# A change to a kernel

A Trainium2 kernel in Tile. Each change is traced through the code before it is run; then its result is given, and at the end why.

## The inputs

From the reference program:

~~~python
D_MODEL = 1024
BATCH = 1
SEQ = 256
DEPTH = 2
CHUNK = 64
N_EVEN = (DEPTH + 1) // 2
N_ODD = DEPTH // 2
EPS = 1e-6
GDN_HEAD_DIM = 128
GDN_WIDTH = D_MODEL // 2
GDN_HEADS = GDN_WIDTH // GDN_HEAD_DIM
CONV_K = 4
S5_WIDTH = D_MODEL - GDN_WIDTH
S5_GROUP = 16
S5_GROUPS = S5_WIDTH // S5_GROUP
S5_STATE = 64
EVEN_IN = 4 * GDN_WIDTH + 2 * GDN_HEADS + S5_WIDTH
DIFF_HEAD_DIM = 64
DIFF_HEADS = D_MODEL // (2 * DIFF_HEAD_DIM)
DIFF_WIDTH = DIFF_HEADS * 2 * DIFF_HEAD_DIM
Q_BLOCK = 128
D_FF = ((8 * D_MODEL // 3 + 127) // 128) * 128
N_EXPERTS = 8
TOP_K = 2
kernel_name = 'hybrid_gdn_s5_diffattn_moe_adaln'
~~~

The reference program's inputs, by name, type and shape:

~~~text
x: float32 [1, 256, 1024]
c: float32 [1, 1024]
ada_w: float32 [2, 1024, 6144]
ada_b: float32 [2, 6144]
norm_mix_w: float32 [2, 1024]
norm_ffn_w: float32 [2, 1024]
even_w_in: float32 [1, 1024, 2568]
even_conv_w: float32 [1, 4, 1536]
even_a_log: float32 [1, 4]
even_dt_bias: float32 [1, 4]
even_gdn_norm_w: float32 [1, 128]
even_lam_re: float32 [1, 32, 64]
even_lam_im: float32 [1, 32, 64]
even_log_step: float32 [1, 32]
even_b_re: float32 [1, 32, 64, 16]
even_b_im: float32 [1, 32, 64, 16]
even_c_re: float32 [1, 32, 16, 64]
even_c_im: float32 [1, 32, 16, 64]
even_d_skip: float32 [1, 512]
even_glu_w: float32 [1, 512, 1024]
even_glu_b: float32 [1, 1024]
even_w_out: float32 [1, 1024, 1024]
even_ffn_w13: float32 [1, 1024, 5632]
even_ffn_w2: float32 [1, 2816, 1024]
odd_w_qkv: float32 [1, 1024, 3072]
odd_q_norm_w: float32 [1, 64]
odd_k_norm_w: float32 [1, 64]
odd_lambda_q1: float32 [1, 64]
odd_lambda_k1: float32 [1, 64]
odd_lambda_q2: float32 [1, 64]
odd_lambda_k2: float32 [1, 64]
odd_subln_w: float32 [1, 128]
odd_w_out: float32 [1, 1024, 1024]
odd_router_w: float32 [1, 1024, 8]
odd_expert_w13: float32 [1, 8, 1024, 5632]
odd_expert_w2: float32 [1, 8, 2816, 1024]
~~~

## The kernel

This version passes the check below. Parts that the changes do not touch are left out, as marked.

~~~python
import math
from contextlib import ExitStack
import numpy as np
import concourse.bass as bass
import concourse.mybir as mybir
F32 = mybir.dt.float32
F32R = mybir.dt.float32r
I32 = mybir.dt.int32
AF = mybir.ActivationFunctionType
ALU = mybir.AluOpType
AX = mybir.AxisListType
PSUM = bass.MemoryType.PSUM
P = 128
T = 256
NT = 2
D = 1024
KD = 8
F = 2816
NF = 22
# ... lines 20 to 26 left out
def _const_array():
    i = np.arange(P)
    parts = []
# ... lines 30 to 42 left out
    _CONST["persist"] = (0, sum(p.shape[1] for p in parts))
# ... lines 44 to 53 left out
    _CONST["total"] = (0, sum(p.shape[1] for p in parts))
    return np.ascontiguousarray(np.concatenate(parts, 1))
CONST = _const_array()
_I = np.arange(P)
# ... lines 58 to 67 stand in the diff
    marks = None
    def mark(self, name):
        if self.marks is not None:
            self.marks.append((self.nc.next_id(), name))
    def nm(self, s):
        self.n += 1
        return f"{s}_{self.n}"
    def ps(self, tag, name="ps"):
        return self.psum.tile([P, 512], F32, tag=tag, name=self.nm(name), bufs=4 if tag == "gd" else 2)
    def raw(self, src, shape3):
        k, n = shape3
        t = self.rawtile()
        v = t[:, : k * n].rearrange("p (k n) -> p k n", n=n)
        self.nc.sync.dma_start(v, src)
        return v
    def rawtile(self):
        pool = self.raws[self.nraw % len(self.raws)]
        self.nraw += 1
        return pool.tile([P, self.RAW], F32, tag="raw", name=self.nm("raw"))
    def split(self, src, n):
# ... lines 88 to 95 stand in the diff
            hs = h.rearrange("p (a b) -> p a b", b=src.shape[2])
            l = l.rearrange("p (a b) -> p a b", b=src.shape[2])
        act = nc.scalar.activation(hs, src, AF.Copy)
        dve = nc.vector.tensor_tensor(l, src, hs, op=ALU.subtract)
        self.lastsplit = [act.ins, dve.ins]
        return hi[:, :n], lo[:, :n]
    def debug(self, name, ap, sl=None):
        if name in self.dbg:
            d = self.dbg[name]
            self.nc.sync.dma_start(d if sl is None else sl(d), ap)
# ... lines 106 to 111 left out
    def transpose(self, out, in_):
        k = in_.shape[0]
        self.nc.tensor.transpose(out, in_, self.ident[:k, :k])
    def rsqrt(self, out, in_, scale, eps):
        nc = self.nc
        n = out.shape[1]
        t = self.sm.tile([P, 16], F32, tag="rsq", name=self.nm("rsq"), bufs=4)
        nc.gpsimd.tensor_scalar(t[:, :n], in_, scale, eps, op0=ALU.mult, op1=ALU.add)
        nc.gpsimd.tensor_tensor(out, t[:, :n], self.mhalf[:, :n], op=ALU.pow)
    def build(self, upto=99):
        tc, nc, a = self.tc, self.nc, self.a
        ctx = ExitStack()
        with ctx:
# ... lines 125 to 130 left out
            self.wp = ent(tc.tile_pool(name="wsplit", bufs=2))
# ... lines 132 to 140 left out
            self.raws = [self.rawp] * 5 + [self.rawp2] * 4
            self.wps = [self.wp] * 2 + [self.wp2] * 2
            with tc.tile_pool(name="ffn", bufs=1) as self.fp:
# ... lines 144 to 148 left out
            with tc.tile_pool(name="att", bufs=1) as self.ap_:
# ... lines 150 to 154 left out
            with tc.tile_pool(name="moe", bufs=1) as self.mp, tc.tile_pool(name="rawp3", bufs=self.R3) as rawp3:
                self.scr = self.mp
                self.raws, self.nraw = self.raws + [rawp3] * self.R3, 0
                self.moe()
    def cond(self):
        self.mark("cond")
        nc, a, cp = self.nc, self.a, self.cp
        c8 = self.prep.tile([KD, P], F32, name="c8")
        nc.scalar.dma_start(c8, a["c"].rearrange("o (k p) -> (o k) p", p=P))
        npst = _CONST["persist"][1]
# ... lines 165 to 174 stand in the diff
        nc.vector.tensor_copy(self.condr, condc.unsqueeze(2).to_broadcast([P, KD, 32]))
    def consts(self):
# ... lines 177 to 182 left out
        rA = self.prep.tile([P, P], F32, name="rowsA")
# ... lines 184 to 186 left out
        pt = self.ps("ms")
        self.transpose(pt[:, :P], rA)
        self.colA = cp.tile([P, P], F32, name="colA")
        nc.vector.tensor_copy(self.colA, pt[:, :P])
    def load_x(self):
        self.x = self.cp.tile([P, NT, D], F32, name="x")
        self.ssq = None
        for tt in range(NT):
            self.nc.sync.dma_start(self.x[:, tt, :], self.a["x"][0, tt * P:(tt + 1) * P, :])
            for n in range(4):
                self.square(tt, slice(256 * n, 256 * n + 256), 4)
    def ada(self, l, js, on_pe=True):
        prev = None
        for j in js:
            cur = (l, j) + self.ada_sums(l, j, on_pe)
# ... lines 202 to 210 stand in the diff
    def ada_sums(self, l, j, on_pe):
        self.mark(f"ada{l}_{j}")
        nc, a = self.nc, self.a
# ... lines 214 to 220 stand in the diff
                                     start=(r == 0), stop=(r == 1))
            if self.early:
                nc.vector.tensor_copy(s, pg[:, :256])
            else:
                nc.scalar.activation(s, pg[:, :256], AF.Copy)
            return s, self.c("sel32")
        with self.behind(self.later):
# ... lines 228 to 231 left out
    def ada_end(self, l, j, s, who):
        self.mark(f"ada{l}_{j}")
        nc = self.nc
        which, o = j // 4, j % 4
        pb = self.ps(self.adatag, "gvb")
        if which in (2, 5):
            key = (l, which // 3)
            if key not in self.gates:
                self.gates[key] = self.cp.tile([P, D], F32, tag="gate", name=self.nm("gate"), bufs=2)
            b = self.scr.tile([1, 256], F32, tag="adab", name=self.nm("adab"), bufs=1)
            nc.sync.dma_start(b, self.a["ada_b"][l:l + 1, 256 * j:256 * j + 256])
            nc.gpsimd.tensor_tensor(s[0:1, :], s[0:1, :], b, op=ALU.add)
            nc.tensor.matmul(pb[:, :256], who.to_broadcast([P, P]), s, start=True, stop=True)
# ... lines 245 to 257 stand in the diff
            self.ssq = self.sm.tile([P, NT, 4], F32, tag="ss", name=self.nm("ss"), bufs=2)
            self.nsq = parts
        c = cols.start * parts // D
        t = self.scr.tile([P, 256], F32, tag="sqj", name=self.nm("sqj"), bufs=1)
        self.lasts = [nc.scalar.activation(t[:, :cols.stop - cols.start], self.x[:, tt, cols], AF.Square,
                                           accum_out=self.ssq[:, tt, c:c + 1]).ins]
    def behind(self, ins):
        ctx = ExitStack()
        for i in ins:
            ctx.enter_context(self.tc.issue_after(i))
        return ctx
    def norm_scale(self):
        nc = self.nc
        tot = self.sm.tile([P, NT], F32, tag="sst", name=self.nm("sst"), bufs=2)
        self.lasts.append(nc.vector.tensor_reduce(tot, self.ssq[:, :, :self.nsq], axis=AX.X, op=ALU.add).ins)
        rs = self.sm.tile([P, NT], F32, tag="rs", name=self.nm("rs"), bufs=2)
        self.rsqrt(rs, tot, 1.0 / D, EPS)
# ... lines 275 to 277 left out
    RF = 2
    R3 = 3
# ... lines 280 to 285 stand in the diff
    def residual(self, *args, **kw):
        with self.tc.high_priority(self.HP):
            return self.residual_(*args, **kw)
    def modnorm_(self, l, which, pool, xtags, full=False, hilo=True, fpool=None, ftag="hF", fbufs=1):
# ... lines 290 to 293 left out
        if len(xtags) == 1:
            t = pool.tile([P, 4, NT, 512], F32, tag=xtags[0], name=self.nm("xn"))
            xn = [t[:, n] for n in range(2)]
        else:
            xn = [pool.tile([P, NT, 512], F32, tag=t, name=self.nm("xn")) for t in xtags]
        for n in range(2):
            half = slice(512 * n, 512 * n + 512)
            dve = nc.vector.tensor_scalar(xn[n][:, 0, :], self.x[:, 0, half], rs[:, 0:1], None, op0=ALU.mult)
            nc.scalar.activation(xn[n][:, 1, :], self.x[:, 1, half], AF.Copy, scale=rs[:, 1:2])
        self.lasts[1] = dve.ins
        hT = pool.tile([P, KD, 2, T], F32R, name=self.nm("hT"), tag="hT") if hilo else None
        hF = (fpool or pool).tile([P, KD, T], F32, name=self.nm("hF"), tag=ftag, bufs=fbufs) if full else None
        for k2 in range(0, KD, 2):
            two = slice(k2, k2 + 2)
            pt = self.ps("gd", "tr").rearrange("p (k t) -> p k t", k=2)
            f = hF[:, two, :] if full else self.scr.tile([P, 2, T], F32, tag="hf", name=self.nm("hf"), bufs=2)
# ... lines 310 to 322 left out
    def proj_T(self, out, hT, wh, wl, col, n, kd=KD, step=None):
        nc = self.nc
        for k in range(kd):
            o = k * n + col
            nc.tensor.matmul(out, wh[:, o:o + P], hT[:, k, 0, :], start=(k == 0), stop=False)
            nc.tensor.matmul(out, wh[:, o:o + P], hT[:, k, 1, :], start=False, stop=False)
            nc.tensor.matmul(out, wl[:, o:o + P], hT[:, k, 0, :], start=False, stop=(k == kd - 1))
# ... lines 330 to 335 left out
    def even_layer(self, upto, ent):
# ... lines 337 to 342 left out
        self.scr = self.ev = ev = ent(tc.tile_pool(name="even", bufs=1))
        self.tmp = ent(tc.tile_pool(name="s5tmp", bufs=self.S5B))
        self.tab = ent(tc.tile_pool(name="s5tab", bufs=2))
        self.cst2 = ev.tile([P, _CONST["total"][1] - _CONST["persist"][1]], F32, name="cst2")
        with tc.tile_pool(name="early", bufs=1) as self.prep:
# ... lines 348 to 350 left out
            self.early, self.adatag = True, "ms"
            first = self.ada(0, (0, 4, 1, 5, 2, 6, 3, 7))
            for _ in range(self.A0):
                next(first)
            self.s5_loads()
            for _ in range(self.A1):
                next(first)
            self.load_x()
            for _ in range(self.A2):
                next(first)
            self.s5_prep()
            wba = self.prep.tile([P, KD, 8], F32, name="wba")
# ... lines 363 to 386 stand in the diff
        w = self.WEAVE
        self.weave((0, w[0], self.w_in_steps(hT)), (w[1], w[2], self.s5_steps()), (w[3], w[4], self.ahead(self.gdn_steps(0), self.HG)),
                   (w[5], w[6], self.ahead(self.gdn_steps(1), self.HG)), (w[7], w[8], self.ada(0, range(8, 20))))
        self.s5_glu()
        self.debug("yTa", self.yTa.bitcast(F32), lambda d: d)
        ychunks = [self.raw(a["even_w_out"][0][:, 256 * i:256 * i + 256].rearrange("(k p) n -> p k n", p=P), (KD, 256))
                   for i in range(4)]
        for _ in self.out_proj(ychunks, lambda k: (self.yTa, k) if k < 4 else (self.yTb[(k - 4) // 2], k % 2), 0,
                               ((4, 5, 6, 7), (0, 1)), ((2, 3),), ("mm", "mm", "ms", "ms")):
            pass
        self.adatag = "ms"
        self.debug("xm0", self.x, lambda d: d.rearrange("(t p) n -> p t n", p=P))
    def ahead(self, steps, offset):
        while True:
            with self.tc.high_priority(offset):
                try:
                    next(steps)
# ... lines 404 to 410 stand in the diff
        heap = [(start, n, step, gen) for n, (start, step, gen) in enumerate(lanes)]
        heapq.heapify(heap)
        while heap:
            t, n, step, gen = heapq.heappop(heap)
            try:
                next(gen)
            except StopIteration:
                continue
            heapq.heappush(heap, (t + step, n, step, gen))
    def s5_loads(self):
        self.mark("s5loads")
        nc, a, ev, prep = self.nc, self.a, self.ev, self.prep
# ... lines 423 to 443 left out
    def s5_prep(self):
# ... lines 445 to 449 left out
        pt = self.ps("gd")
# ... lines 451 to 475 left out
        thl, p1, n1, s2, s3, rlo, rh = (t16(x) for x in ("thl", "p1", "n1", "s2", "s3", "rlo", "rh"))
# ... lines 477 to 479 left out
        V.tensor_scalar(n1, p1, MAG, MAG, op0=ALU.add, op1=ALU.subtract)
        V.tensor_tensor(p1, p1, n1, op=ALU.subtract)
# ... lines 482 to 496 left out
        u1, n1 = t16("u1"), t16("n1b")
        V.tensor_tensor(u1, rh, rlo, op=ALU.add)
        V.tensor_scalar(n1, u1, self.MAG, self.MAG, op0=ALU.add, op1=ALU.subtract)
        V.tensor_tensor(u1, u1, n1, op=ALU.subtract)
        nc.scalar.activation(sin1, u1, AF.Sin, scale=6.283185)
        nc.scalar.activation(n1, u1, AF.Abs)
        nc.scalar.activation(cos1, n1, AF.Sin, scale=-6.283185, bias=self.halfpi)
# ... lines 504 to 520 left out
    def s5_maps(self):
# ... lines 522 to 527 left out
        for kind in range(2):
# ... lines 529 to 537 left out
            pt = self.ps("gd")
# ... lines 539 to 543 left out
        for kind, t in enumerate(cin):
# ... lines 545 to 547 left out
            pt = self.ps("gd")
# ... lines 549 to 583 left out
    def out_proj(self, chunks, yk, l, ahead, last, tags, then=None):
        nc = self.nc
        sums = []
        for n, parts in enumerate((ahead, last)):
            for i, w in enumerate(chunks):
# ... lines 589 to 591 left out
                pp = sums[i]
                for ks in parts:
                    wh, wl = self.split(w[:, ks[0]:ks[-1] + 1, :], 256 * len(ks))
                    for k in ks:
                        y, kk = yk(k)
                        h, lo = (x[:, (k - ks[0]) * 256:(k - ks[0]) * 256 + 256] for x in (wh, wl))
                        first, end = k == ahead[0][0], k == last[-1][-1]
                        for tt in range(NT):
                            s = slice(tt * P, (tt + 1) * P)
                            out = pp[:, 256 * tt:256 * tt + 256]
                            nc.tensor.matmul(out, y[:, kk, 0, s], h, start=(first and tt == 0), stop=False)
                            nc.tensor.matmul(out, y[:, kk, 1, s], h, start=False, stop=False)
                            nc.tensor.matmul(out, y[:, kk, 0, s], lo, start=False, stop=(end and tt == 1))
                    yield
                if n == 1:
                    for tt in range(NT):
                        self.residual(pp[:, 256 * tt:256 * tt + 256], self.gates[(l, 0)], tt, slice(256 * i, 256 * i + 256))
                    if then:
                        then(i)
            if n == 0:
                yield "ahead"
    def residual_(self, ps, gate, tt, cols):
        nc = self.nc
        t = self.scr.tile([P, 256], F32, tag="res", name=self.nm("res"), bufs=2)
        n = cols.stop - cols.start
# ... lines 617 to 623 stand in the diff
        HT = [P, NH, NT]
        NB = NH * NT
        def t8(name, pool=pr):
            return pool.tile(HT, F32, name=name)
        def flat(x):
            return x.rearrange("p h t -> p (h t)")
        dtb = pr.tile([P, NH], F32, name="dtb")
# ... lines 631 to 641 stand in the diff
        beta, gc = self.beta, self.gc
        V.tensor_tensor(av, pv[:, 4:8, :], dtb.unsqueeze(2).to_broadcast(HT), op=ALU.add)
# ... lines 644 to 649 left out
        S.activation(em, em, AF.Ln, bias=1.0)
# ... lines 651 to 655 left out
        pc = self.ps("ms", "pc")
# ... lines 657 to 664 left out
        pl = self.ps("ms", "pl")
# ... lines 666 to 680 left out
        for out, mask, x, y in ((self.dm, "mstrict", gc, ngc), (self.dq, "mcausal", ngc, gc)):
            r1 = pr.tile(B3, F32, tag="r1", name=self.nm("r1"))
            r2 = pr.tile(B3, F32, tag="r2", name=self.nm("r2"))
            G.tensor_tensor(r1, each(mask), along(x), op=ALU.add)
            G.tensor_tensor(r2, each("ident2"), along(y), op=ALU.mult)
            pd = self.ps("ms", "pd")
# ... lines 687 to 689 left out
    def w_in_steps(self, hT):
        self.mark("w_in")
        nc, a, ev = self.nc, self.a, self.ev
        w_in = a["even_w_in"][0]
        def cols(c0):
            return self.raw(w_in[:, c0:c0 + 256].rearrange("(k p) n -> p k n", p=P), (KD, 256))
        for hp in range(2):
            ws = [cols(512 * kind + 256 * hp) for kind in (1, 0, 2)]
            ts = [ev.tile([P, 2, T], F32, tag="qkv"[kind] + "s", name=self.nm("qkvs"), bufs=2) for kind in (1, 0, 2)]
            for w, t, kind in zip(ws, ts, (1, 0, 2)):
# ... lines 700 to 706 stand in the diff
                    blk = 4 * kind + 2 * hp + i
                    def cw(j):
                        return self.colB[:, 12 * j + blk:12 * j + blk + 1]
                    nc.scalar.activation(acc, pp[:, :T], AF.Copy, scale=cw(3))
                    for j in (1, 2, 3):
                        nc.vector.scalar_tensor_tensor(acc[:, j:], pp[:, :T - j], cw(3 - j), acc[:, j:],
                                                       op0=ALU.mult, op1=ALU.add)
                    nc.scalar.activation(t[:, i, :], acc, AF.Silu)
                    yield
        self.zw = ev.tile([P, NT, 512], F32, name="zw", tag="zw")
        for i in range(2):
            wz = cols(1536 + 256 * i)
            parts = [self.split(wz[:, 4 * h:4 * h + 4, :], 1024) for h in range(2)]
            for tt in range(NT):
                self.mark("z")
                pz = self.ps("mm", "pz")
                for k in range(KD):
                    wh, wl = (x[:, (k % 4) * 256:(k % 4) * 256 + 256] for x in parts[k // 4])
                    self.tok3(pz[:, :256], hT, k, tt, wh, wl, k == 0, k == KD - 1)
                zs = self.zw[:, tt, 256 * i:256 * i + 256]
                nc.scalar.activation(zs, pz[:, :256], AF.Silu)
                yield
    def gdn_steps(self, hp):
        nc, gd = self.nc, self.gd
        V, S, G, PE = nc.vector, nc.scalar, nc.gpsimd, nc.tensor
# ... lines 732 to 737 left out
        def tile(name, shape, bufs=2, dt=F32):
            return gd.tile(list(shape), dt, tag=name, name=self.nm(name), bufs=bufs)
# ... lines 740 to 744 left out
        pss = self.ps("gd", "pss")
# ... lines 746 to 760 left out
            prow = self.ps("gd", "prow")
# ... lines 762 to 767 left out
        pkk = self.ps("gd", "pkk")
        for b, (hh, tt) in enumerate(blks):
# ... lines 770 to 773 left out
        for b, (hh, tt) in enumerate(blks):
# ... lines 775 to 797 left out
        pt = self.ps("gd", "pxt")
# ... lines 799 to 803 left out
        ptr = self.ps("gd", "ptr")
        for b, (hh, tt) in enumerate(blks):
# ... lines 806 to 811 left out
        ptr = self.ps("gd", "ptr")
        for b, (hh, tt) in enumerate(blks):
# ... lines 814 to 817 left out
        for m in (2, 4, 8, 16, 32):
            self.mark(mk)
            pp = self.ps("gd", "pp")
# ... lines 821 to 825 left out
            pq = self.ps("gd", "pq")
# ... lines 827 to 836 left out
        pws = [self.ps("gd", "pw") for _ in range(2)]
# ... lines 838 to 842 left out
        pu = self.ps("gd", "pu")
# ... lines 844 to 849 left out
        po = self.ps("gd", "pog")
# ... lines 851 to 858 left out
                pwS = self.ps("gd", "pwS")
# ... lines 860 to 864 left out
                pS = self.ps("gd", "pS")
# ... lines 866 to 890 left out
        for b, (hh, tt) in enumerate(blks):
# ... lines 892 to 896 left out
        py = self.ps("gd", "pyt")
# ... lines 898 to 900 left out
            self.yTa = self.ev.tile([P, 4, 2, T], F32R, tag="hT", name="yTa")
# ... lines 902 to 906 left out
    def s5_glu(self):
# ... lines 908 to 919 left out
        for b in range(4):
            pp = []
            for i in range(2):
                wh, wl = self.split(gw[i][:, :, b * P:(b + 1) * P], 4 * P)
                p1 = self.ps("mm", "pglu")
# ... lines 925 to 937 left out
    def s5_steps(self):
# ... lines 939 to 941 left out
        for b in range(4):
# ... lines 943 to 945 left out
            for i in range(4):
# ... lines 947 to 949 left out
                pb = self.ps("ms", "bu")
                for kind in range(2):
                    nc.tensor.matmul(pb[:, kind * T:(kind + 1) * T], self.wb[kind][o:o + 32, b, :],
                                     self.uT[o:o + 32, b, :], start=True, stop=True)
                pb = pb.rearrange("p (k t) -> p k t", t=T)
                def t2(tag):
                    return tmp.tile([P, 2, T], F32, tag=tag, name=self.nm(tag))
                tcs, tsn, z = t2("s5a"), t2("s5b"), t2("s5c")
                V.tensor_tensor(tcs, pb, cosv, op=ALU.mult)
                V.tensor_tensor(tsn, pb, sinv, op=ALU.mult)
                V.tensor_tensor(tcs[:, 0, :], tcs[:, 0, :], tsn[:, 1, :], op=ALU.add)
                V.tensor_tensor(tcs[:, 1, :], tcs[:, 1, :], tsn[:, 0, :], op=ALU.subtract)
                for kind in range(2):
                    V.tensor_tensor_scan(z[:, kind, :], self.mag[:, pr:pr + 1].to_broadcast([P, T]), tcs[:, kind, :], 0.0,
# ... lines 964 to 966 left out
                (G if i in self.OSP else V).tensor_tensor(os_, z, sinv, op=ALU.mult)
                if py is None:
                    py = self.ps("ms", "py")
                for n, (m, x) in enumerate(((crT, oc[:, 0, :]), (ncrT, os_[:, 1, :]), (nciT, os_[:, 0, :]), (nciT, oc[:, 1, :]))):
                    nc.tensor.matmul(py[o:o + 32, :T], m[:, b, o:o + 32], x, start=(n == 0), stop=(n == 3))
                yield
            V.scalar_tensor_tensor(self.uT[:, b, :], self.uT[:, b, :], self.colB[:, 48 + b:49 + b], py[:, :T],
                                   op0=ALU.mult, op1=ALU.add)
    def dense_ffn(self):
        self.mark("ffn")
        nc, a, fp = self.nc, self.a, self.fp
        hT, _, _ = self.modnorm(0, 1, fp, ("xn0", "xn1"))
        rest = self.ada_rest(((0, range(20, 24)), (1, range(self.CUT))))
        acc = [[self.ps("gd", "facc") for _ in range(2)] for _ in range(NT)]
        w13, w2 = a["even_ffn_w13"][0], a["even_ffn_w2"][0]
        wait = []
        def down(steps):
            self.mark("ffn_down")
            parts = [self.split(w, D) for f, hf, w in steps]
            for tt in range(NT):
                for (f, hf, w), (wh, wl) in zip(steps, parts):
                    for n in range(2):
                        cs = slice(512 * n, 512 * n + 512)
                        self.tok3(acc[tt][n], hf, 0, tt, wh[:, cs], wl[:, cs], f == 0, f == NF - 1)
        for c in range(NF // 2):
            wa = [self.raw(w13[:, o + 256 * c:o + 256 * c + 256].rearrange("(k p) n -> p k n", p=P), (KD, 256))
                  for o in (0, F)]
            w2r = self.raw(w2[256 * c:256 * c + 256, :].rearrange("(k p) n -> p k n", p=P), (2, D))
            for i in range(2):
                f = 2 * c + i
                self.mark("ffn_up")
                pp = self.ps("mm", "pab")
                for x in range(2):
                    with self.behind(() if c else self.later if i + x else self.lasts):
                        wh, wl = self.split(wa[x][:, :, i * P:(i + 1) * P], KD * P)
                    self.proj_T(pp[:, x * T:(x + 1) * T], hT, wh, wl, 0, P)
                sg = fp.tile([P, T], F32, tag="sg", name=self.nm("sg"), bufs=2)
                nc.scalar.activation(sg, pp[:, :T], AF.Silu)
                h = fp.tile([P, T], F32, tag="h", name=self.nm("h"), bufs=2)
# ... lines 1006 to 1012 left out
                wait.append((f, hf, w2r[:, i, :]))
                if f >= self.RF:
                    next(rest, None)
        for _ in rest:
            pass
        down(wait)
        for tt in range(NT):
# ... lines 1020 to 1022 left out
    def diff_attention(self):
        self.mark("att")
        nc, a, ap = self.nc, self.a, self.ap_
        V, S, G, PE = nc.vector, nc.scalar, nc.gpsimd, nc.tensor
# ... lines 1027 to 1030 left out
        pt = self.ps("ms")
        self.transpose(pt[:, :2], rC.rearrange("r i d -> r (i d)"))
        wcol = ap.tile([P, 2], F32, name="wcol")
        V.tensor_scalar(wcol[:, 0:1], pt[:, 0:1], 0.125, None, op0=ALU.mult)
        V.tensor_copy(wcol[:, 1:2], pt[:, 1:2])
# ... lines 1036 to 1038 left out
        lt = ap.tile([P, 4, 64], F32, tag="ex", name="lt", bufs=2)
        for i, n in enumerate(("odd_lambda_q1", "odd_lambda_k1", "odd_lambda_q2", "odd_lambda_k2")):
            S.dma_start(lt[:, i, :], a[n].to_broadcast([P, 64]))
        lp = ap.tile([P, 2, 64], F32, tag="ex", name="lp", bufs=2)
# ... lines 1043 to 1047 left out
        V.tensor_tensor(nlam, ls[:, 1:2], ls[:, 0:1], op=ALU.subtract)
        V.tensor_scalar(nlam, nlam, -LAMBDA_INIT, None, op0=ALU.add)
        msk = ap.tile([P, T], F32, name="amask")
        S.dma_start(msk, a["amask"])
        hT, _, _ = self.modnorm(1, 0, ap, ("oT",))
        yT = ap.tile([P, KD, 2, T], F32R, name="oT", tag="oT")
        rest = self.ada_rest(((1, range(self.CUT, 24)),))
        wq = a["odd_w_qkv"][0]
        def tile(name, shape, bufs=2):
# ... lines 1057 to 1076 stand in the diff
                for tt in range(NT):
                    self.mark("v")
                    pv = self.ps("mm", "pv")
                    for k in range(KD):
                        wh, wl = (x[:, (k % 4) * 256:(k % 4) * 256 + 256] for x in parts[k // 4])
                        self.tok3(pv[:, :256], hT, k, tt, wh, wl, k == 0, k == KD - 1)
                    S.activation(vt[:, tt, :], pv[:, :256], AF.Copy)
# ... lines 1084 to 1093 stand in the diff
                sq, ss = tile("sq", (P, 2, T), 1), tile("ssq", (P, 8))
                G.tensor_tensor(sq, x, x, op=ALU.mult)
                for i in range(2):
                    for tt in range(NT):
                        o = 4 * i + 2 * tt
                        PE.matmul(pss[:, o:o + 2], sq[:, i, tt * P:(tt + 1) * P], self.c("sm"), start=True, stop=True)
                V.tensor_copy(ss, pss[:, :8])
                self.rsqrt(rn[:, kind].rearrange("p i t f -> p (i t f)"), ss, 1.0 / 64, EPS)
                yield
                self.mark("heads")
            S.activation(q, q, AF.Copy, scale=wcol[:, 0:1])
            prow = self.ps("mm", "prow")
            for i in range(2):
                for tt in range(NT):
                    for hf in range(2):
                        c = i * T + tt * P
                        PE.matmul(prow[64 * hf:64 * hf + 64, c:c + P], rn[:, 1, i, tt, hf:hf + 1].to_broadcast([P, 64]),
                                  self.ident, start=True, stop=True)
            V.scalar_tensor_tensor(k, k, wcol[:, 1:2], prow.rearrange("p (i t) -> p i t", t=T), op0=ALU.mult, op1=ALU.mult)
            ready[hp] = rn
            yield
        def queries(hp, tt):
# ... lines 1116 to 1122 stand in the diff
            ex = tile("ex", (P, 2, 2, T), 2)
            mx, den = tile("mx", (P, 2, 2), 4), tile("den", (P, 2, 2), 4)
            for hf in range(2):
                r = slice(64 * hf, 64 * hf + 64)
                psc = self.ps("gd", "psc")
# ... lines 1128 to 1137 left out
            yield
            self.mark("heads")
# ... lines 1140 to 1142 left out
            ptp = self.ps("ms", "ptp")
# ... lines 1144 to 1146 left out
                for kt in range(tt + 1):
                    self.transpose(ptp[:, i * nk + kt * P:i * nk + (kt + 1) * P], pr[:, i, kt * P:(kt + 1) * P])
# ... lines 1149 to 1155 stand in the diff
                    PE.matmul(po[:, i * P:(i + 1) * P], pT[:, i * nk + kt * P:i * nk + (kt + 1) * P],
                              vt[:, kt, i * P:(i + 1) * P], start=(kt == 0), stop=(kt == tt))
# ... lines 1158 to 1163 left out
            yield
            self.mark("heads")
            pot = self.ps("ms", "pot")
            for i in range(2):
                self.transpose(pot[:, i * P:(i + 1) * P], on[:, i])
            p2 = pot[:, :T].rearrange("p (i t) -> p i t", i=2)
            hh = slice(2 * hp, 2 * hp + 2)
            S.activation(yT[:, hh, 0, s], p2, AF.Copy)
            V.tensor_tensor(yT[:, hh, 1, s], p2, yT[:, hh, 0, s], op=ALU.subtract)
            yield
        def ahead():
            while 3 not in ready:
                yield
            chunks = [self.raw(a["odd_w_out"][0][:, 256 * i:256 * i + 256].rearrange("(k p) n -> p k n", p=P), (KD, 256))
                      for i in range(4)]
            steps = self.out_proj(chunks, lambda k: (yT, k), 1, ((0, 1, 2, 3), (4, 5)), ((6, 7),), ("mm", "mm", "gd", "gd"),
                                  then=lambda i: self.route(i))
            for x in steps:
                if x == "ahead":
                    break
# ... lines 1184 to 1191 stand in the diff
            pass
    def router(self):
        self.mark("router")
        nc, cp = self.nc, self.cp
        V, S, PE = nc.vector, nc.scalar, nc.tensor
# ... lines 1197 to 1200 left out
        psh = self.ps("ms", "psh")
# ... lines 1202 to 1204 left out
        xT = self.ap_.tile([P, 2 * KD, T], F32, name="xT", tag="hT")
        plg = self.plg = self.ps("ms", "plg")
        def chunk(c):
            self.mark("router")
            px = self.ps("gd", "xT").rearrange("p (k t) -> p k t", k=2)
# ... lines 1210 to 1212 left out
            self.xTlast = S.activation(xT[:, 2 * c:2 * c + 2, :], px, AF.Copy).ins
# ... lines 1214 to 1221 left out
        V, S, G, PE = nc.vector, nc.scalar, nc.gpsimd, nc.tensor
# ... lines 1223 to 1231 left out
        for tt in range(NT):
# ... lines 1233 to 1235 left out
        for tt in range(NT):
# ... lines 1237 to 1248 left out
        ppos = self.ps("ms", "ppos")
# ... lines 1250 to 1265 left out
            pcnt = self.ps("ms", "pcnt")
# ... lines 1267 to 1277 left out
        for tt in range(NT):
# ... lines 1279 to 1297 left out
    def mtile(self, name, shape, bufs=1, dt=F32R):
        return self.mp.tile(list(shape), dt, tag=name, name=self.nm(name), bufs=bufs)
    def gather(self, e, pos):
        self.mark(f"gather{e}")
        V, S, PE, tile = self.nc.vector, self.nc.scalar, self.nc.tensor, self.mtile
        Pt = tile("Pt", (P, NT, P), 1, F32)
        for tt in range(NT):
            ins = V.tensor_scalar(Pt[:, tt], self.c("iota")[:, :P], pos[:, tt, e:e + 1], None, op0=ALU.is_equal).ins
        self.lasts = [self.xTlast, ins]
        xg = tile("xg", (P, KD, 2, P))
        for k4 in range(0, KD, 4):
            px = self.ps("ms", "px").rearrange("p (k s) -> p k s", k=4)
# ... lines 1310 to 1321 left out
        prow = self.ps("ms", "prow")
        for tt in range(NT):
# ... lines 1324 to 1327 left out
    def up(self, e, c, xg, hs):
        self.mark(f"up{e}")
        nc, tile = self.nc, self.mtile
        V, S, PE = nc.vector, nc.scalar, nc.tensor
        w13 = self.a["odd_expert_w13"][0, e]
        pab = self.ps("mm", "pab")
        for kg in range(2):
# ... lines 1335 to 1339 left out
            for k2 in range(2):
                wh, wl = self.split(t[:, 1024 * k2:1024 * k2 + 1024], 1024)
# ... lines 1342 to 1350 left out
        pt = self.ps("ms", "pth")
        for i in range(2):
            self.transpose(pt[:, i * P:(i + 1) * P], h[:, i * P:(i + 1) * P])
        hT = tile("hTe", (P, 2, 2, P), NF // 2)
# ... lines 1355 to 1358 left out
    def down(self, e, hs):
        self.mark(f"down{e}")
        PE = self.nc.tensor
        w2 = self.a["odd_expert_w2"][0, e]
        py = [self.ps("gd", "py") for _ in range(2)]
        for c in range(NF // 2):
            w2r = self.raw(w2[256 * c:256 * c + 256, :].rearrange("(k p) n -> p k n", p=P), (2, D))
            for i in range(2):
                f = 2 * c + i
                wh, wl = self.split(w2r[:, i, :], D)
# ... lines 1369 to 1374 left out
    def down_last(self, e, hs, PT):
        self.mark(f"down{e}")
        PE = self.nc.tensor
        w2 = self.a["odd_expert_w2"][0, e].rearrange("(k p) n -> p k n", p=P)
        for q in range(4):
            cols = slice(256 * q, 256 * q + 256)
            py = self.ps("gd", "py")[:, :256]
            for f0 in range(0, NF, 8):
                n = min(8, NF - f0)
                w = self.raw(w2[:, f0:f0 + n, cols], (n, 256))
                for g in range(0, n, 4):
                    m = min(4, n - g)
                    wh, wl = self.split(w[:, g:g + m, :], 256 * m)
# ... lines 1388 to 1400 left out
        V, S, PE, tile = self.nc.vector, self.nc.scalar, self.nc.tensor, self.mtile
# ... lines 1402 to 1406 left out
        for tt in range(NT):
            px = self.ps("ms", "psc")[:, :n]
# ... lines 1409 to 1431 left out
~~~

## The check

Each version is built for the chip and then run in the instruction-level simulator with its race detector on. The run must end, and the outputs must be finite and agree with the reference within bounds. A version can fail by a data race, a semaphore race, a deadlock, NaN or inf, wrong values, a read of memory that it has not written, or a refusal by the build. The simulator fills memory that was never written with NaN and refuses most reads of bytes that still belong to an earlier tile. Tile gives a tile its slot at its first write; tiles of one tag take their slots in the order in which the code first writes them, while other ready work may be reordered; a deadlock over slots is found when the kernel is built.

## Change 1, to the kernel above

~~~diff
--- before.py
+++ after.py
@@ -58,10 +58,12 @@
 AMASK = np.ascontiguousarray(np.where((_I[:, None] < CH) & (np.arange(T)[None, :] >= T - CH), NEG, 0.0).astype(np.float32))
 class Trunk:
     MAG = 1.5 * 2.0 ** 23
-    WEAVE = (3.0, 0, 3.8, 24, 2.53, 36, 2.53, 28, 4.36)
+    WEAVE = (3.15, 2, 3.8, 24, 2.53, 36, 2.78, 28, 5.45)
     CUT = 14
-    OSP = (1, 2, 3)
+    OSP = (0, 1, 2, 3)
     S5B = 2
+    WB = 1
+    U = (6, 6)
     def __init__(self, tc, a, out, dbg=None):
         self.tc, self.nc, self.a, self.out, self.dbg = tc, tc.nc, a, out, dbg or {}
         self.n = self.nraw = self.nsplit = 0
@@ -88,8 +90,9 @@
         nc = self.nc
         pool = self.wps[self.nsplit % len(self.wps)]
         self.nsplit += 1
-        hi = pool.tile([P, self.WN], F32R, tag="whi", name=self.nm("whi"))
-        lo = pool.tile([P, self.WN], F32R, tag="wlo", name=self.nm("wlo"))
+        n1 = 2 if pool is self.wp else self.WB
+        hi = pool.tile([P, self.WN], F32R, tag="whi", name=self.nm("whi"), bufs=n1)
+        lo = pool.tile([P, self.WN], F32R, tag="wlo", name=self.nm("wlo"), bufs=n1)
         h, l = hi[:, :n], lo[:, :n]
         hs = h
         if len(src.shape) == 3:
@@ -165,10 +168,9 @@
         self.cst = cp.tile([P, npst], F32, name="cst")
         nc.scalar.dma_start(self.cst, a["consts"][:, :npst])
         self.ident = self.c("ident")
-        s8 = self.prep.tile([KD, P], F32, name="s8")
-        nc.scalar.activation(s8, c8, AF.Silu)
+        nc.scalar.activation(c8, c8, AF.Silu)
         pt = self.ps("ms")
-        self.transpose(pt[:, :KD], s8)
+        self.transpose(pt[:, :KD], c8)
         condc = self.prep.tile([P, KD], F32, name="condc")
         nc.vector.tensor_copy(condc, pt[:, :KD])
         self.condr = cp.tile([P, KD, 32], F32, name="condr")
@@ -202,9 +204,13 @@
             if prev:
                 self.ada_end(*prev)
             prev = cur
+            if self.early:
+                self.ada_end(*prev)
+                prev = None
             yield
-        self.ada_end(*prev)
-        yield
+        if prev:
+            self.ada_end(*prev)
+            yield
     def ada_rest(self, parts):
         for l, js in parts:
             yield from self.ada(l, js, on_pe=False)
@@ -214,7 +220,7 @@
         w = self.raw(a["ada_w"][l, :, j * 256:(j + 1) * 256].rearrange("(k p) n -> p k n", p=P), (KD, 256))
         s = self.scr.tile([P, 256], F32, tag="adas", name=self.nm("adas"), bufs=2)
         if on_pe:
-            pg = self.ps("mm", "gv")
+            pg = self.ps(self.adatag, "gv")
             for r in range(2):
                 for g in range(4):
                     nc.tensor.matmul(pg[32 * g:32 * g + 32, :256], self.condr[:, g + 4 * r, :], w[:, g + 4 * r, :],
@@ -245,13 +251,14 @@
             nc.scalar.activation(self.gates[key][:, 256 * o:256 * o + 256], pb[:, :256], AF.Copy)
             return
         for b in range(2):
-            nc.tensor.matmul(pb[:, b:b + 1], s[:, b * P:(b + 1) * P], who, start=True, stop=True)
+            pe = nc.tensor.matmul(pb[:, b:b + 1], s[:, b * P:(b + 1) * P], who, start=True, stop=True)
         col = self.modc[(l, which)][:, 2 * o:2 * o + 2]
         b0 = l * 48 + j * 2
         nc.vector.tensor_tensor(col, pb[:, :2], self.colA[:, b0:b0 + 2], op=ALU.add)
         if which in (1, 4):
             w0 = (96 if which == 1 else 112) + l * 8 + 2 * o
-            nc.vector.scalar_tensor_tensor(col, col, 1.0, self.colA[:, w0:w0 + 2], op0=ALU.add, op1=ALU.mult)
+            dve = nc.vector.scalar_tensor_tensor(col, col, 1.0, self.colA[:, w0:w0 + 2], op0=ALU.add, op1=ALU.mult)
+            self.lastada = [pe.ins, dve.ins]
     def square(self, tt, cols, parts):
         nc = self.nc
         if self.ssq is None:
@@ -280,6 +287,8 @@
     KB = 6
     A0, A1, A2 = 0, 1, 0
     OA, OB = 66, 2.0
+    ORDER = (("qk", 0), ("v", 0), ("qk", 1), ("v", 1), ("qk", 2), ("qk", 3), ("v", 2), ("v", 3))
+    HA, HB, QA = 15, 15.6, 5
     def modnorm(self, *args, **kw):
         with self.tc.high_priority(self.HP):
             return self.modnorm_(*args, **kw)
@@ -363,24 +372,43 @@
             nc.sync.dma_start(wba, a["even_w_in"][0][:, 2048:2056].rearrange("(k p) n -> p k n", p=P))
             nc.sync.dma_start(self.wr, a["odd_router_w"][0].rearrange("(k p) e -> p k e", p=P))
             nc.sync.dma_start(self.cst2, a["consts"][:, _CONST["persist"][1]:])
-            for _ in first:
-                pass
+            w_in = a["even_w_in"][0]
+            wu = []
+            for j in range(self.A0 + self.A1 + self.A2, 9):
+                for i in range(2):
+                    if j == self.U[i]:
+                        wu.append(self.raw(w_in[512 * i:512 * i + 512, 2056:2568].rearrange("(k p) n -> p k n", p=P), (4, 512)))
+                next(first, None)
             self.early, self.adatag = False, "mm"
-            w_in = a["even_w_in"][0]
             hT, hF, _ = self.modnorm(0, 0, ev, ("uT", "zw"), full=True, fpool=self.prep)
             self.debug("hF", hF, lambda d: d.rearrange("(k p) t -> p k t", p=P))
             self.s5_maps()
-            wu = [self.raw(w_in[:, 2056 + 256 * i:2312 + 256 * i].rearrange("(k p) n -> p k n", p=P), (KD, 256))
-                  for i in range(2)]
             self.uT = ev.tile([P, 4, T], F32, name="uT", tag="uT")
-            for b in range(4):
-                wh, wl = self.split(wu[b // 2][:, :, (b % 2) * P:(b % 2 + 1) * P], KD * P)
-                pu = self.ps("mm")
-                self.proj_T(pu[:, :T], hT, wh, wl, 0, P)
-                nc.scalar.activation(self.uT[:, b, :], pu[:, :T], AF.Copy)
+            pu = [self.ps("mm", "pu") for _ in range(2)]
+            pba = self.ps("gd", "pba")
+            self.wps, self.nsplit = [self.wp, self.wp, self.prep], 0
+            for k2 in range(KD // 2):
+                self.mark("u")
+                with self.behind(self.lastada[1:] if k2 == 3 else ()):
+                    wh, wl = self.split(wu[k2 // 2][:, 2 * (k2 % 2):2 * (k2 % 2) + 2, :], 1024)
+                with self.behind(self.lastada[:1] if k2 == 2 else ()):
+                    for k in (2 * k2, 2 * k2 + 1):
+                        for tt in range(NT):
+                            nc.tensor.matmul(pba[:, tt * 8:tt * 8 + 8], hF[:, k, tt * P:(tt + 1) * P], wba[:, k, :],
+                                             start=(k == 0 and tt == 0), stop=(k == KD - 1 and tt == 1))
+                    for b in range(4):
+                        out = pu[b // 2][:, (b % 2) * T:(b % 2 + 1) * T]
+                        for kk in range(2):
+                            k, o = 2 * k2 + kk, slice(512 * kk + b * P, 512 * kk + b * P + P)
+                            nc.tensor.matmul(out, wh[:, o], hT[:, k, 0, :], start=(k == 0 and b % 2 == 0), stop=False)
+                            nc.tensor.matmul(out, wh[:, o], hT[:, k, 1, :], start=False, stop=False)
+                            mm = nc.tensor.matmul(out, wl[:, o], hT[:, k, 0, :], start=False, stop=(k == KD - 1 and b % 2 == 1))
+            for b in range(2):
+                nc.scalar.activation(self.uT[:, 2 * b:2 * b + 2, :].rearrange("p b t -> p (b t)"), pu[b], AF.Copy)
             self.debug("uT", self.uT, lambda d: d.rearrange("(b p) t -> p b t", p=P))
-            with self.behind(self.lastsplit):
-                self.gdn_gates(hF, wba)
+            self.wps, self.nsplit, self.WB = [self.wp], 0, 2
+            with self.behind(self.lastsplit + self.later + [mm.ins]):
+                self.gdn_gates(pba)
         self.gd = ent(tc.tile_pool(name="gdn", bufs=2, reuse_waits="tile"))
         self.yTa = None
         self.qkv = {}
@@ -404,7 +432,7 @@
                 except StopIteration:
                     return
             yield
-    HG = 1
+    HG = 20
     @staticmethod
     def weave(*lanes):
         import heapq
@@ -617,7 +645,7 @@
         nc.vector.tensor_tensor(t[:, :n], ps, gate[:, cols], op=ALU.mult)
         nc.vector.tensor_tensor(self.x[:, tt, cols], self.x[:, tt, cols], t[:, :n], op=ALU.add)
         self.square(tt, cols, 4)
-    def gdn_gates(self, hF, wba):
+    def gdn_gates(self, pba):
         self.mark("gdn_gates")
         nc, a, ev, pr = self.nc, self.a, self.ev, self.prep
         V, S, G, PE = nc.vector, nc.scalar, nc.gpsimd, nc.tensor
@@ -631,11 +659,6 @@
         nea = pr.tile([P, NH], F32, name="nea")
         nc.sync.dma_start(dtb, a["even_dt_bias"].to_broadcast([P, NH]))
         nc.sync.dma_start(nea, a["even_a_log"].to_broadcast([P, NH]))
-        pba = self.ps("ms", "pba")
-        for tt in range(NT):
-            for k in range(KD):
-                PE.matmul(pba[:, tt * 8:tt * 8 + 8], hF[:, k, tt * P:(tt + 1) * P], wba[:, k, :],
-                          start=(k == 0), stop=(k == KD - 1))
         pv = pba[:, :16].rearrange("p (t c) -> p c t", c=8)
         av, ab, em, g, ngc, gl = (t8(x) for x in ("av", "ab", "em", "g", "ngc", "gl"))
         self.beta, self.gc, self.eg, self.beg, self.dk = (t8(x, ev) for x in ("beta", "gc", "eg", "beg", "dkc"))
@@ -700,7 +723,8 @@
                 self.qkv[(hp, kind)] = t
                 for i in range(2):
                     self.mark("w_in")
-                    wh, wl = self.split(w[:, :, i * P:(i + 1) * P], KD * P)
+                    with self.behind(self.later if hp == 0 else ()):
+                        wh, wl = self.split(w[:, :, i * P:(i + 1) * P], KD * P)
                     pp = self.ps("mm", "pqkv")
                     self.proj_T(pp[:, :T], hT, wh, wl, 0, P)
                     acc = self.tmp.tile([P, T], F32, tag="cacc", name=self.nm("cacc"))
@@ -1057,20 +1081,23 @@
             return ap.tile(list(shape), F32, tag=name, name=self.nm(name), bufs=bufs)
         qkv = {}
         def project():
-            for hp in range(4):
-                raws = [self.raw(wq[:, D * kind + 256 * hp:D * kind + 256 * hp + 256].rearrange("(k p) n -> p k n", p=P),
-                                 (KD, 256)) for kind in range(3)]
-                for kind in range(2):
-                    t = tile("qk"[kind] + "T", (P, 2, T), 3)
-                    for i in range(2):
-                        self.mark("qk")
-                        with self.behind(() if hp else self.later if kind + i else self.lasts):
-                            wh, wl = self.split(raws[kind][:, :, i * P:(i + 1) * P], KD * P)
-                        pp = self.ps("mm", "pqk")
-                        self.proj_T(pp[:, :T], hT, wh, wl, 0, P)
-                        S.activation(t[:, i, :], pp[:, :T], AF.Copy)
-                        yield
-                    qkv[(hp, kind)] = t
+            for what, hp in self.ORDER:
+                kinds = (0, 1) if what == "qk" else (2,)
+                raws = {kind: self.raw(wq[:, D * kind + 256 * hp:D * kind + 256 * hp + 256].rearrange("(k p) n -> p k n", p=P),
+                                       (KD, 256)) for kind in kinds}
+                if what == "qk":
+                    for kind in kinds:
+                        t = tile("qk"[kind] + "T", (P, 2, T), 3)
+                        for i in range(2):
+                            self.mark("qk")
+                            with self.behind(() if hp else self.later if kind + i else self.lasts):
+                                wh, wl = self.split(raws[kind][:, :, i * P:(i + 1) * P], KD * P)
+                            pp = self.ps("mm", "pqk")
+                            self.proj_T(pp[:, :T], hT, wh, wl, 0, P)
+                            S.activation(t[:, i, :], pp[:, :T], AF.Copy)
+                            yield
+                        qkv[(hp, kind)] = t
+                    continue
                 self.mark("v")
                 vt = tile("v", (P, NT, 256), 2)
                 parts = [self.split(raws[2][:, 4 * h:4 * h + 4, :], 1024) for h in range(2)]
@@ -1084,10 +1111,10 @@
                     yield
                 qkv[(hp, 2)] = vt
         def heads(hp):
-            while (hp, 2) not in qkv:
+            while (hp, 1) not in qkv:
                 yield
             self.mark("heads")
-            q, k, vt = (qkv[(hp, kind)] for kind in range(3))
+            q, k = (qkv[(hp, kind)] for kind in range(2))
             rn = tile("rn", (P, 2, 2, NT, 2), 3)
             for kind, x in ((1, k), (0, q)):
                 pss = self.ps("mm", "pss")
@@ -1116,7 +1143,7 @@
             while hp not in ready:
                 yield
             self.mark("heads")
-            q, k, vt = (qkv[(hp, kind)] for kind in range(3))
+            q, k = (qkv[(hp, kind)] for kind in range(2))
             rq = ready[hp][:, 0, :, tt, :]
             nk = P * (tt + 1)
             s = slice(tt * P, (tt + 1) * P)
@@ -1149,7 +1176,10 @@
             pT = tile("pT", (P, 2 * T))
             S.activation(pT[:, :2 * nk], ptp[:, :2 * nk], AF.Copy)
             yield
+            while (hp, 2) not in qkv:
+                yield
             self.mark("heads")
+            vt = qkv[(hp, 2)]
             po = self.ps("gd", "poa")
             for i in range(2):
                 for kt in range(tt + 1):
@@ -1184,8 +1214,8 @@
                 yield
             final.append(steps)
         ready, final = {}, []
-        self.weave((0, 2.6, project()), (4, 4.0, rest), *((15 + 15.6 * hp, 2.0, heads(hp)) for hp in range(4)),
-                   *((20 + 15.6 * hp + 6 * tt, 4.0, queries(hp, tt)) for hp in range(4) for tt in range(NT)),
+        self.weave((0, 2.6, project()), (4, 4.0, rest), *((self.HA + self.HB * hp, 2.0, heads(hp)) for hp in range(4)),
+                   *((self.HA + self.QA + self.HB * hp + 6 * tt, 4.0, queries(hp, tt)) for hp in range(4) for tt in range(NT)),
                    (self.OA, self.OB, ahead()))
         self.route = self.router()
         for _ in final[0]:
~~~

### Trace

**Step 1. The hunks in order.**
- `WEAVE`, `OSP`, `WB`, `U`: lane times, S5 products on GpSimd, split buffer counts, load points.
- `split`: tags `whi`/`wlo` get `bufs=n1`.
- `cond`: `s8` goes, Silu runs in place on `c8`.
- `ada`: while early, `ada_end` runs before the yield. `ada_sums` takes its PSUM from `self.adatag`.
- `ada_end`: records `lastada`.
- `ORDER`, `HA`, `HB`, `QA`: attention schedule constants.
- `even_layer`: `wu` becomes two row halves, loaded earlier. `pu` is two banks of tag `mm`, `pba` is a bank of tag `gd`, and the splits also use `prep`.
- `HG` becomes 20. `gdn_gates` takes `pba`. `w_in_steps` gets a `behind`.
- `project` follows `ORDER`. `heads` waits for `(hp, 1)`. `queries` waits for `(hp, 2)` before its third part. The lane times are the same numbers under names.

**Step 2. Early ada count.** `A0+A1+A2 = 1`, so `range(1, 9)` makes 8 calls. The generator has 8 yields, one already taken. Calls j=1..7 take the other seven, and j=8 ends it through the `None` default. At j=6 both `U` entries match, so `wu` has two tiles. The last column is j=7, `which = 1`, so `lastada` is set before use. With `prev` None, the tail is skipped. In the late lanes `early` is False, and `if prev` holds as before.

**Step 3. The u projection.** `wu[i]` holds rows 512i..512i+511 as (4, 512). For k2=0, `wu[0][:, 0:2]` is k=0,1. For k2=2, `wu[1][:, 0:2]` is k=4,5. For k2=3, it is k=6,7. The split holds 1024 elements, and `512 * kk + b * P` ends at 1024 for kk=1, b=3. The addresses agree.

Does the start flag lose a sum? In `pu[0]` the start comes with k=0, b=0 and clears the whole bank's bits. Then b=1 with start False finds clear bits and overwrites, as the Trainium skill's PSUM page describes for groups on disjoint columns. `pba` does the same: start only at k=0, tt=0, with columns 0..7 and 8..15. The copy of `pu[b]` to blocks 2b, 2b+1 matches `pu[b // 2]`, half `b % 2`.

**Step 4. Slots in that phase.** The two `pu` tiles fill both `mm` slots, and no other `mm` tile is traced before their copies. `pba` takes one of four `gd` slots. Splits 0, 1 and 3 use `wp` (two buffers) and split 2 uses `prep` (one), so no split waits on a later reader. The growth of `prep` cannot be summed, since `WN` and the pools are left out. `self.later` is also set out of sight.

**Step 5. Even weave.** `w_in` steps come at 3.15n. Its twelfth, the last of hp 1, is at 34.65, before gdn lane 1 starts at 36. The z steps are at 37.8, 40.95, 44.1 and 47.25. When gdn lane 0 reads `zw` and makes `yTa` depends on yields that are left out. The printed loop over five values of m suggests a long lane, but this stays open. In S5, `z` and `sinv` are read by GpSimd at i=0 too. The tile `z` is SBUF, and the same instruction form is used for i=1..3.

**Step 6. Attention: projection times.** The lane steps every 2.6. A qk entry has 4 yields and a v entry has 2. A `qkv` entry is filed on the resume after its last yield.
- `(0,1)` at step 4 = 10.4; `(0,2)` at 15.6.
- `(1,1)` at step 10 = 26; `(1,2)` at 31.2.
- `(2,1)` at step 16 = 41.6; `(3,1)` at step 20 = 52.
- `(2,2)` at 57.2; `(3,2)` at step 24 = 62.4.

Are three q/k buffers and two v buffers enough? The hp 3 q tile starts at 41.6. The hp 0 q and k are last read by queries(0,1)'s first part at 26. The v tile of hp 2 starts at 52, and v0's last reader is at 34. The v tile of hp 3 starts at 57.2, and v1's last reader is at 49.6. Those rotations are sound.

**Step 7. Heads and queries.** `heads(hp)` sets `ready[hp]` in its third part. For hp 2 the parts are 46.2, 48.2 and 50.2. For hp 3 the start is 15 + 46.8 = 61.8, and `(3,1)` was filed at 52, so the parts are 61.8, 63.8 and 65.8. Thus `ready[3]` exists at 65.8.

Before the change, the gate was `(3, 2)` at 62.4, so the attempt at 61.8 only yielded. The parts were 63.8, 65.8 and 67.8.

Queries have four parts, 4.0 apart: scores; transposes and `pT`; `po`; then the `yT` writes. Queries(2,0) starts at 51.2 and writes `yT` at 63.2. Queries(2,1) starts at 15 + 5 + 31.2 + 6 = 57.2. Its third part at 65.2 finds `(2,2)`, and its fourth at 69.2 does `S.activation(yT[:, hh, 0, s], p2, AF.Copy)` with `hh` = 4..5 and `s` = 128..255.

**Step 8. Who reads those bytes first?** The `ahead` lane starts at 66 with step 2.0 and is held by `while 3 not in ready`. Its `out_proj` has `ahead = ((0,1,2,3),(4,5))` with one yield after each part.
- Before: blocked at 66, k=0..3 at 68, k=4,5 at 70, which is after the write at 69.2.
- After: 65.8 is less than 66, so k=0..3 is traced at 66 and k=4,5 at 68. The write comes at 69.2.

At 68, chunk 0 issues `nc.tensor.matmul(out, y[:, kk, 0, s], h, ...)` for k=4,5 and tt=1. This reads `yT[:, 4:6, :, 128:256]`, and no earlier instruction has written those bytes. The generator has no other wait: `ready` speaks of hp 3's norms, not of hp 2's output.

**Step 9. Does Tile repair the order?** Dependencies come from the access history in code order. The matmul at 68 has no write to wait for in those columns, and the write at 69.2 becomes a write after that read. So the matmul precedes the data on every schedule. `yT` does have its slot, through the hp 0 and hp 1 writes, hence no slot deadlock.

The slot is tag `oT`, whose earlier tile is modnorm's `[P, 4, NT, 512]`, the same 4096 elements. k=4 begins at element 2048. The printed lines write only the first 2048 elements of that tile. The bytes read are therefore either an earlier tile's or never written.

**Step 10. Other places in attention.** The `mm` sums of `out_proj` are taken from 66 on. The last heads `mm` tile is at 65.8 and the last projection one before 62.4, so no new hold appears. k=0..3 at 66 were written by 53.6. The last part, k=6,7, runs after the weave. `vt` is now fetched after its own wait.

**Step 11. Weighing.** The even-layer rewrite holds in the printed lines. The certain fault is the earlier `ready[3]`, which lets the output projection read hp 2's second token block 1.2 time units before it is traced as written. The forecast is a refused read of unwritten or foreign bytes. NaN or wrong values would be the later face of the same fault.

Verdict before the run: it reads memory that it has not written, or goes out of bounds (chance of passing: 4 in 100).

### Result

The version read memory that it had not written, or went out of bounds.

~~~text
RuntimeError: Attempt to read data for sbuf tensor oT_5351 (id: 795) accessed memory that's potentially conflicting with
  - hT_552_3063 (line 313, 
~~~

## Trying a fix

Step 8 found this fault. The message's `oT_5351` is `yT`, read over bytes still under `hT_552_3063`, as step 9 foresaw; the text after `line 313` is cut. The `ahead` lane must wait for the `yT` writes themselves, because `ready[3]` records only norms.

~~~diff
--- before.py
+++ after.py
@@ -1201,7 +1201,8 @@
             S.activation(yT[:, hh, 0, s], p2, AF.Copy)
             V.tensor_tensor(yT[:, hh, 1, s], p2, yT[:, hh, 0, s], op=ALU.subtract)
+            wrote.add((hp, tt))
             yield
         def ahead():
-            while 3 not in ready:
+            while 3 not in ready or any((h, t) not in wrote for h in range(3) for t in range(NT)):
                 yield
             chunks = [self.raw(a["odd_w_out"][0][:, 256 * i:256 * i + 256].rearrange("(k p) n -> p k n", p=P), (KD, 256))
@@ -1214,5 +1215,5 @@
                 yield
             final.append(steps)
-        ready, final = {}, []
+        ready, final, wrote = {}, [], set()
         self.weave((0, 2.6, project()), (4, 4.0, rest), *((self.HA + self.HB * hp, 2.0, heads(hp)) for hp in range(4)),
                    *((self.HA + self.QA + self.HB * hp + 6 * tt, 4.0, queries(hp, tt)) for hp in range(4) for tt in range(NT)),
~~~

The lane now yields at 66 and 68 and starts at 70, after the write at 69.2, so k=0..5 are all written. Queries never wait on this lane, so the wait ends. The k=6,7 part still follows the weave. At most two more `gd` tiles are held beside the late scores, and four exist. Wrong values or a race in parts that the stopped run did not reach remain possible. Chance of passing: 86 in 100.

The patched version passed the check.

The run confirms the wait on `wrote`; the patched version was not run on a chip. It cures the fault: the `ahead` lane now names all the `yT` writes that its parts before `"ahead"` read. It gives up a little: k=0..3, written by 53.6, also wait, from 66 to 70. A second wait between the parts could spare that. The even-layer hunks passed with the rest, and none is proven alone.

## Why change 1 failed

By the check's rule, most reads of bytes that still belong to an earlier tile are refused, as this matmul's was, and Tile takes dependencies from traced accesses in code order, so a write traced later cannot protect an earlier read. Before the change only the lanes' gates and times together did: `ready[3]` came at 67.8, which put k=4,5 at 70, after the write at 69.2. A chip would be harmed (not run): the matmul consumes stale bytes.

The trace in hindsight. The forecast was right. Steps 7 and 8 decided it and hold when recounted, as do the filing times of step 6 and the element offset 2048 of step 9. Step 9 left open whether the bytes were "either an earlier tile's or never written"; the message settles it as an earlier tile's. Steps 4 and 5 rested on left-out lines (`WN`, `self.later`, the yields of `gdn_steps`) and said so. The pass of the patched version, which keeps those hunks, shows that they hold together under the check, but fills in none of those counts.

To carry over. When a change alters a generator's gate or a lane's times in a weave, recompute the times of the lanes that depend on it and check that each read is still traced after the write it needs, since Tile cannot order a read behind a write traced after it. Lane times together with gates on other things can give that order, as they did before the change; a condition that names the write keeps it when the gates or times move.
